# A change to a kernel

A Trainium2 kernel in raw Bass. Each change is traced through the code before it is run; then its result is given, and at the end why.

## The inputs

From the reference program:

~~~python
D_MODEL = 1024
BATCH = 1
SEQ = 512
DEPTH = 2
N_A = DEPTH // 2
N_B = DEPTH - N_A
HEAD_DIM = 64
MEM_LEN = 256
N_MEM_HEADS = 4
MEM_WIDTH = N_MEM_HEADS * HEAD_DIM
MIX_WIDTH = D_MODEL - MEM_WIDTH
CONV_CH = MIX_WIDTH
CONV_WIDTH = 31
N_FOX_HEADS = MIX_WIDTH // HEAD_DIM
D_FF = 2816
FFN_CONV_WIDTH = 3
BLOCK_Q = 128
RMS_EPS = 1e-6
LN_EPS = 1e-5
ROPE_THETA = 10000.0
N_SB_HEADS = D_MODEL // (2 * HEAD_DIM)
N_DSA_HEADS = D_MODEL // (2 * HEAD_DIM)
N_IDX_HEADS = 4
IDX_DIM = 64
DSA_TOPK_MAX = 256
N_DIFF_HEADS = D_MODEL // (2 * HEAD_DIM)
DIFF_DIM = HEAD_DIM
D_FF_2 = ((-(-8 * D_MODEL // 3)) + 255) // 256 * 256
SB_W = N_SB_HEADS * HEAD_DIM
DSA_W = N_DSA_HEADS * HEAD_DIM
EVEN_SPLITS = (SB_W, SB_W, SB_W, DSA_W, HEAD_DIM, HEAD_DIM, N_IDX_HEADS * IDX_DIM, IDX_DIM, N_IDX_HEADS)
EVEN_IN = sum(EVEN_SPLITS)
EVEN_OUT = SB_W + DSA_W
DIFF_W = N_DIFF_HEADS * 2 * DIFF_DIM
N_EVEN = (DEPTH + 1) // 2
N_ODD = DEPTH // 2
ALPHA = (2 * DEPTH) ** 0.25
def setup_inputs(seed=0):
    out = dict(first_inputs(seed))
    for name, value in second_inputs(seed + 1).items():
        if name != "x":
            out[name + "_2"] = value
    return out
def setup_inputs(seed=0):
    import zlib
    import numpy as np
    out = dict(_drawn_inputs(seed))
    spreads = {}
    factors = {'b_glu': 3.468,
     'ln_b': 3.742,
     'g_kv': 2.741,
     'g_mem': 8.0,
     'b_mod_2': 4.014,
     'lam_q1_2': 6.522,
     'lam_k1_2': 5.073,
     'lam_q2_2': 4.9,
     'lam_k2_2': 8.0,
     'subln_g_2': 22.841,
     'b_dw_f': 3.641}
    for name, (base, spread) in spreads.items():
        noise = np.random.default_rng([zlib.crc32(name.encode()), seed]).standard_normal(out[name].shape)
        drawn = base * np.exp(spread * noise) if base else spread * noise
        out[name] = jnp.asarray(drawn.astype(out[name].dtype))
    for name, factor in factors.items():
        out[name] = (out[name] * factor).astype(out[name].dtype)
    return out
~~~

## The kernel

This version passes the check below. Parts that the changes do not touch are left out, as marked.

~~~python
import itertools
import math
from contextlib import ExitStack
import concourse.bass as bass
from concourse import mybir
F32 = mybir.dt.float32
F32R = mybir.dt.float32r
B16 = mybir.dt.bfloat16
I32 = mybir.dt.int32
ACT = mybir.ActivationFunctionType
ALU = mybir.AluOpType
AX = mybir.AxisListType
P = 128
# ... lines 14 to 16 left out
QT = SEQ // P
MEM = 256
DH = 64
# ... lines 20 to 27 left out
OUT_BANK = 7
# ... lines 29 to 43 left out
MOD_STRIP = 1024
MOD_PARTS = 12
# ... lines 46 to 50 left out
def build(nc, a, out):
    ctx = ExitStack()
    with ctx:
        def sb(name, shape, dt=F32, where=ctx):
# ... lines 55 to 65 left out
        before = sb("before", [P, P])
# ... lines 67 to 81 left out
        probsT = sb("probsT", [P, 2, 2, SEQ])
        small = sb("small", [P, 128])
        eps_rms, eps_ln = small[:, 0:1], small[:, 1:2]
        neg_lam, gate_bias = small[:, 2:3], small[:, 3:4]
# ... lines 86 to 90 left out
        neg_max, row_sum, row_inv = small[:, 16:32], small[:, 32:48], small[:, 48:64]
# ... lines 92 to 113 left out
        row_of, rows = {}, 0
# ... lines 115 to 119 left out
        with ExitStack() as side:
            hH = sb("hH", [P, KD, SEQ], F32R, side)
            hL = sb("hL", [P, KD, SEQ], F32R, side)
# ... lines 123 to 140 left out
        with ExitStack() as main:
            gH = sb("gH", [P, KD, SEQ], F32R, main)
            gL = sb("gL", [P, KD, SEQ], F32R, main)
# ... lines 144 to 160 left out
            gate = sb("gate", [P, SEQ], F32, main)
# ... lines 162 to 171 left out
            chosen = sb("chosen", [P, QT, SEQ], F32, main)
# ... lines 173 to 179 left out
        ps = ctx.enter_context(nc.psum_tensor("ps", [P, 8, SEQ], F32))
# ... lines 181 to 187 left out
        def at(t, k, lo=0, hi=SEQ):
# ... lines 189 to 193 left out
            def __init__(self, name, engine):
                self.sem = ctx.enter_context(nc.semaphore(name))
                self.count = START
                self.engine = engine
                Signal.made.append(self)
# ... lines 199 to 219 left out
        scaled, normed, gate_ready = Signal("scaled", "dve"), Signal("normed", "dve"), Signal("gate_ready", "dve")
        heads_taken, rows_in = Signal("heads_taken", "act"), Signal("rows_in", "pe")
        summed, sums_in, turned_heads = Signal("summed", "pe"), Signal("sums_in", "pe"), Signal("turned_heads", "pe")
        logits_in, turned_in, value_in = Signal("logits_in", "pe"), Signal("turned_in", "pe"), Signal("value_in", "pe")
# ... lines 224 to 232 left out
        squares, roots, highs = Signal("squares", "act"), Signal("roots", "act"), Signal("highs", "act")
        swapped, gates = Signal("swapped", "act"), Signal("gates", "act")
        ff_pre, ff_silu, ff_high = Signal("ff_pre", "act"), Signal("ff_silu", "act"), Signal("ff_high", "act")
        staged, exp_in, turned_act = Signal("staged", "act"), Signal("exp_in", "act"), Signal("turned_act", "act")
# ... lines 237 to 241 left out
        parts, lows = Signal("parts", "dve"), Signal("lows", "dve")
# ... lines 243 to 262 left out
            def __init__(self, form, kt, pieces, width, tokens, gain):
                self.n, self.slot, self.part = len(Strip.made), len(Strip.made) % 2, len(Strip.made) % SLOTS
                Strip.made.append(self)
                self.form, self.kt, self.pieces, self.width, self.tokens, self.gain = form, kt, pieces, width, tokens, gain
                Strip.landed[self.slot] += 16 * len(pieces)
                self.all_landed = Strip.landed[self.slot]
                wide = -(-tokens // (2 * P)) if form == "B" else -(-width // P)
                self.tiles = [Tile(self, f) for f in range(wide)]
                self.size = kt * width
# ... lines 272 to 279 left out
            def __init__(self, strip, f):
                self.strip, self.f = strip, f
                self.bank = next(Tile.ring)
                self.slot = len(Tile.made) % 4
                Tile.made.append(self)
                self.done = tile_done.reserve(1) + 1
                self.free = bank_read[self.bank].reserve(1)
                self.read = self.free + 1
# ... lines 288 to 327 left out
            def __init__(self, form, count, kt, pieces, take, width=STRIP, tokens=SEQ, gain=None, order=None):
                self.form, self.kt, self.take = form, kt, take
                self.strips = [Strip(form, kt, pieces(s), width, tokens, gain(s) if gain else None) for s in range(count)]
                for s, st in enumerate(self.strips):
                    st.run, st.s = self, s
                loads.extend(self.strips)
                self.prepare, self.order, self.errands = None, order, no_errands
                take.attach(self)
# ... lines 336 to 413 left out
        def columns(w, lo, n, k0=0, kt=KD):
            return span(w.rearrange("(k p) c -> p k c", p=P)[:, k0:k0 + kt, :], lo, n)
        def plain(w, lo=0, k0=0, kt=KD):
# ... lines 417 to 420 left out
            def __init__(self, signal_high, signal_low, tiles, first=0):
                self.signal_high, self.signal_low, self.first, self.tiles = signal_high, signal_low, first, tiles
                self.high0, self.low0 = signal_high.reserve(tiles), signal_low.reserve(tiles)
# ... lines 424 to 460 left out
            def __init__(self, dst, scale=1.0):
                self.dst, self.scale = dst, scale
# ... lines 463 to 471 left out
            def __init__(self, dst, n=SEQ, first=0, scale=1.0):
                self.dst, self.n, self.first, self.scale = dst, n, first, scale
# ... lines 474 to 478 left out
            def __init__(self, dst, scale=lambda s: 1.0):
                self.dst, self.scale = dst, scale
# ... lines 481 to 484 left out
        class TakeValues(Take):
            def __init__(self, dst):
                self.dst = dst
# ... lines 488 to 491 left out
            def scalar_tile(self, act, tile):
                if tile.f == 0:
                    to, values = self.halves(tile)
                    act.wait_ge(tile_done.sem, tile.done)
                    act.activation(to, values, ACT.Copy).then_inc(bank_read[tile.bank].sem, 1)
            def vector_tile(self, dve, tile):
                if tile.f == 1:
                    to, values = self.halves(tile)
# ... lines 500 to 502 left out
            def __init__(self, dst, root):
                self.dst, self.root = dst, root
# ... lines 505 to 514 left out
            def __init__(self, layer):
                self.layer = layer
# ... lines 517 to 523 left out
            def __init__(self, dst, scale=lambda f: 1.0):
                self.dst, self.scale = dst, scale
# ... lines 526 to 576 left out
        class TakeResidual(Take):
            def __init__(self, gain=None, then=None, norm=None, aside=None, step0=0):
                self.gain, self.then, self.norm, self.aside, self.step0 = gain, then, norm, aside, step0
# ... lines 580 to 602 left out
            def vector_take(self, dve, s, st):
# ... lines 604 to 615 left out
                first, second = st.tiles
# ... lines 617 to 636 left out
                if self.then == "split":
                    for tile in st.tiles:
                        k = 2 * s + tile.f
                        x, mine = xT[:, k, :], hH[:, k, :].bitcast(F32)
# ... lines 641 to 646 left out
        class TakeGlu(Take):
# ... lines 648 to 650 left out
            def scalar_take(self, act, s, st):
                value, gate_in = st.tiles
# ... lines 653 to 656 left out
            def vector_take(self, dve, s, st):
                value, gate_in = st.tiles
# ... lines 659 to 687 left out
        class TakeFF(Take):
            def __init__(self, first, conv=None):
                self.first, self.conv = first, conv
# ... lines 691 to 769 left out
            def vector_plain(self, dve):
                for s, st in self.numbered():
                    gate_in, value = st.tiles
# ... lines 773 to 780 left out
            def __init__(self, first=0, tiles=KD):
                self.first, self.tiles = first, tiles
                self.gate = Gate(highs, lows, tiles, first)
# ... lines 784 to 795 left out
        def spread_quarters(pe, bank, src, row=0):
# ... lines 797 to 809 left out
            def __init__(self, take, columns=False):
                self.take, self.gate, self.columns = take, take.gate, columns
                self.summed0, self.root0 = summed.reserve(2 if columns else 1), roots.reserve(2 if columns else 1)
                self.inverted0 = inverted.reserve(1)
# ... lines 814 to 834 left out
        class NormParts(Parts):
# ... lines 836 to 871 left out
            def scalar(self, act):
# ... lines 873 to 880 left out
                for k in range(KD):
# ... lines 882 to 888 left out
                    else:
                        act.activation(xT[:, k, :], xT[:, k, :], ACT.Identity, bias=col(self.bname, self.k0 + k)
                                       ).then_inc(highs.sem, 1)
# ... lines 892 to 900 left out
            def low(self, dve, k):
                if self.modulated:
                    dve.wait_ge(plains.sem, self.plain0 + k + 1)
                    dve.tensor_tensor(hL[:, k, :], tmpA[:, k % 4, :], hH[:, k, :].bitcast(F32), ALU.subtract).then_inc(lows.sem, 1)
            def vector(self, dve):
                if self.bname:
# ... lines 907 to 918 left out
                    dve.reciprocal(quarter_std, quarter_var).then_inc(inverted.sem, 1)
                    dve.wait_ge(spread_out.sem, self.spread0 + 1)
                    self.centre(dve, 0)
                else:
                    dve.wait_ge(roots.sem, self.root0 + 1)
                    dve.reciprocal(quarter_inv, quarter_std).then_inc(inverted.sem, 1)
# ... lines 925 to 937 left out
        class Stage:
            apart = True
            def __init__(self):
                stages.append(self)
# ... lines 942 to 948 left out
            def __init__(self, prepare, *made, source=None, apart=False):
                super().__init__()
                self.prepare, self.runs, self.apart = prepare, made, apart
                self.sourceH, self.sourceL = source or (hH, hL)
                if isinstance(prepare, LateRoot):
                    made[0].prepare = prepare
# ... lines 955 to 966 left out
        class FeedForward(Stage):
            apart = False
# ... lines 969 to 1002 left out
            def __init__(self, q, k, values, out, ready, keys=SEQ, masked=True, row=None, blend=False, folded=False):
                self.folded = folded
                self.q, self.k, self.values, self.out, self.ready = q, k, values, out, ready
                self.keys, self.masked, self.row, self.blend = keys, masked, row, blend
                self.heads = 1 if blend else 2
        class PairGate:
            def __init__(self, pairs):
                self.order = [p.out for p in pairs]
                self.high0, self.low0 = highs.reserve(len(pairs)), lows.reserve(len(pairs))
            def high(self, pe, k):
                if k in self.order:
                    pe.wait_ge(highs.sem, self.high0 + self.order.index(k) + 1)
            def low(self, pe, k):
                if k in self.order:
                    pe.wait_ge(lows.sem, self.low0 + self.order.index(k) + 1)
        class Gates(Parts):
            def __init__(self, *gates):
                self.gates, self.gate = gates, self
            def high(self, pe, k):
                for g in self.gates:
                    g.high(pe, k)
            def low(self, pe, k):
# ... lines 1025 to 1037 stand in the diff
                self.gate = PairGate(pairs) if norm is None else norm.attach(pairs)
                self.taken0 = heads_taken.reserve(len(pairs)) if norm else 0
                self.before = [(bank_read[b], bank_read[b].count) for first in sets for b in (first, first + 1) if b < RING]
                self.plan(pace)
            def plan(self, pace):
                tiles = [t for run in self.fill for st in run.strips for t in st.tiles]
# ... lines 1044 to 1048 left out
                upto = pace or self.slots
                for s in range(self.slots):
# ... lines 1051 to 1053 left out
                self.copies, self.takes = [[] for _ in range(self.slots + 3)], [[] for _ in range(self.slots + 3)]
                done = 0
                for s in range(self.slots):
                    done += self.steps[s]
                    for t, end in zip(tiles, ends):
                        if done - self.steps[s] < end <= done:
                            self.copies[s + 1].append(t)
                            self.takes[s + t.strip.run.take.lag].append(t)
            def seen(self, t):
# ... lines 1063 to 1079 stand in the diff
                    lo = hh * DH
                    mm = pe.matmul(ps[:, bank + hh, 0:seen], pair.q[lo:lo + DH, qt * P:qt * P + P], pair.k[lo:lo + DH, 0:seen],
                                   start=True, stop=True)
                    if not pair.masked or pair.folded:
                        mm.then_inc(logits_in.sem, 1)
                if pair.masked and not pair.folded:
                    for hh in range(2):
                        pe.matmul(ps[:, bank + hh, seen - P:seen], ident16[:, :], causal16[:, :], start=False, stop=True,
                                  skip_group_check=True).then_inc(logits_in.sem, 1)
            def turn(self, pe, t):
                n, pair, qt = self.units[t]
                pe.wait_ge(scaled.sem, self.scaled0 + t + 1)
                for hh in range(pair.heads):
                    for k in range(self.seen(t) // P):
                        mm = pe.transpose(ps[:, self.bank(t) + hh, k * P:k * P + P], self.prob(t, hh)[:, k * P:k * P + P], ident[:, :])
                mm.then_inc(turned_in.sem, 1)
            def value(self, pe, t):
                n, pair, qt = self.units[t]
# ... lines 1098 to 1113 stand in the diff
                for run in self.fill:
                    for st in run.strips:
                        for tile in st.tiles:
                            yield from run.tile_steps(pe, tile, *self.source)
            def tensor(self, pe):
                for signal, count in self.before:
                    pe.wait_ge(signal.sem, count)
                fill, units = self.filling(pe), len(self.units)
                for s in range(self.slots):
                    half = -(-self.steps[s] // 2)
                    if s < units:
# ... lines 1125 to 1147 stand in the diff
                        for hh in range(2):
                            c = self.mine(s) + hh
                            act.wait_ge(max_in.sem, self.max0 + 2 * s + hh + 1)
# ... lines 1151 to 1162 stand in the diff
                            split_high(act, tile.strip.n + 2)
                    if self.norm:
                        self.norm.scalar_slot(act, s)
                    if self.beside:
# ... lines 1167 to 1172 stand in the diff
                    if s < units:
                        n, pair, qt = self.units[s]
                        seen, bank = self.seen(s), self.bank(s)
                        for hh in range(2):
                            c = self.mine(s) + hh
                            m = neg_max[:, c:c + 1]
                            dve.wait_ge(logits_in.sem, self.logits0 + 2 * s + hh + 1)
                            if pair.row is None:
                                dve.tensor_reduce(m, ps[:, bank + hh, 0:seen], AX.X, ALU.max, negate=True).then_inc(max_in.sem, 1)
                            else:
# ... lines 1183 to 1209 stand in the diff
                        self.beside.vector_slot(dve, s)
                if self.beside:
                    self.beside.vector_rest(dve)
# ... lines 1213 to 1226 stand in the diff
                self.norm = norm
            def high(self, pe, k):
                if k == 0:
                    pe.wait_ge(normed.sem, self.norm.normed0 + HeadNorm.FIRST)
                if k == 1:
# ... lines 1232 to 1235 left out
        class HeadNorm:
            FIRST = 6
            def attach(self, pairs):
                n = len(pairs)
# ... lines 1240 to 1242 left out
                self.heads = [range(0, self.FIRST), range(self.FIRST, n)]
# ... lines 1244 to 1247 left out
            def bank(self, n):
                return 2 * (n % 2) if n < self.FIRST else 13 - n
            def quarters(self, batch):
                return (acc, accq)[batch][:, 0:P]
            def mean(self, pe, batch):
                if batch == 0:
                    for signal, count in self.free:
                        pe.wait_ge(signal.sem, count)
                heads = self.heads[batch]
# ... lines 1257 to 1272 left out
            def take_scalar(self, act, n):
                act.activation(difQ[:, n, :], ps[:, OUT_BANK, :], ACT.Copy).then_inc(heads_taken.sem, 1)
# ... lines 1275 to 1281 left out
            def high(self, act, n):
                act.wait_ge(normed.sem, self.normed0 + n + 1)
                act.activation(gH[:, n, :], difK[:, n, :], ACT.Copy).then_inc(highs.sem, 1)
# ... lines 1285 to 1299 left out
            def invert(self, dve, batch):
                dve.wait_ge(roots.sem, self.root0 + batch + 1)
                dve.reciprocal(self.quarters(batch), self.quarters(batch)).then_inc(inverted.sem, 1)
# ... lines 1303 to 1307 left out
            def low(self, dve, n):
                dve.wait_ge(highs.sem, self.gate.high0 + n + 1)
                dve.tensor_tensor(gL[:, n, :], difK[:, n, :], gH[:, n, :].bitcast(F32), ALU.subtract).then_inc(lows.sem, 1)
# ... lines 1311 to 1329 left out
        class GateRows:
            def __init__(self, forget, mixed, first):
                self.forget, self.mixed, self.first = forget, mixed, first
            def load(self, pool):
# ... lines 1334 to 1336 left out
                for p in range(FOX // 2):
                    if p >= 2:
                        pool.wait_ge(max_in.sem, self.mixed.max0 + 8 * (self.first + p - 1))
                    for hh in range(2):
                        h = 2 * p + hh
                        pool.dma_start(gate_rows[:, p % 2, hh, :], gate_kept[h].partition_broadcast(P)).then_inc(rows_landed[p % 2], 16)
        class Tokens:
            def __init__(self, tiles, arrived, first):
                self.tiles, self.arrived, self.first = tiles, arrived, first
                self.root0, self.normed0 = roots.reserve(len(tiles)), normed.reserve(len(tiles))
# ... lines 1347 to 1353 left out
            def scale(self, dve):
                for t, (src, to) in enumerate(self.tiles):
                    c = self.first + t
                    dve.wait_ge(roots.sem, self.root0 + t + 1)
                    dve.reciprocal(tok_inv[:, c:c + 1], tok_std[:, c:c + 1])
                    dve.drain()
                    dve.tensor_scalar(to, src, tok_inv[:, c:c + 1], None, ALU.mult).then_inc(normed.sem, 1)
        class TokenGate:
            def __init__(self, tokens):
                self.tokens = tokens
                self.turned0 = turned_heads.reserve(KD)
                self.high0, self.low0 = highs.reserve(KD), lows.reserve(KD)
            def turn(self, pe, k):
                if k == 0:
                    pe.wait_ge(normed.sem, self.tokens.normed0 + QT)
                if k >= 2:
                    pe.wait_ge(lows.sem, self.low0 + k - 1)
                for t, (src, to) in enumerate(self.tokens.tiles):
                    last = pe.transpose(ps[:, 6 + k % 2, t * P:t * P + P], to[:, k * P:k * P + P], ident[:, :])
                last.then_inc(turned_heads.sem, 1)
# ... lines 1374 to 1389 left out
            def __init__(self):
                self.turned0, self.taken0 = turned_heads.reserve(KD), heads_taken.reserve(KD)
                self.turned = self.turned0 + KD
# ... lines 1393 to 1403 left out
            def __init__(self, tokens, raw_turn):
                self.tokens, self.raw_turn = tokens, raw_turn
                self.turned0 = turned_heads.reserve(KD // 2)
                self.high0, self.low0 = highs.reserve(KD // 2), lows.reserve(KD // 2)
# ... lines 1408 to 1430 left out
        class Modulation:
# ... lines 1432 to 1434 left out
            def __init__(self):
                self.summed0 = mod_summed.reserve(MOD_PARTS)
                self.formed0, self.turned0 = mod_formed.reserve(4 * MOD_PARTS), mod_turned.reserve(MOD_PARTS)
                self.rows0, self.taken0 = mod_rowed.reserve(MOD_PARTS), mod_taken.reserve(MOD_PARTS)
            def load(self, pool, first, parts):
                for n in range(first * KD, (first + parts) * KD):
# ... lines 1441 to 1443 left out
                    layer, lo = p // (MOD_PARTS // 2), p % (MOD_PARTS // 2) * MOD_STRIP
# ... lines 1445 to 1469 left out
            def turn(self, pe, p):
                pe.wait_ge(mod_rowed.sem, self.rows0 + p + 1)
                for c in range(self.TURNS):
                    last = pe.transpose(ps[:, self.BANK, c * P:c * P + P], mod_rows[:, c * P:c * P + P], ident[:, :])
                last.then_inc(mod_turned.sem, 1)
# ... lines 1475 to 1489 left out
            def __init__(self, modulation, first, parts):
                self.modulation, self.first, self.parts = modulation, first, parts
                self.adds, self.forms, self.turns, self.settles, self.biases = {}, {}, {}, {}, set()
# ... lines 1493 to 1550 left out
            def bank(self, j):
                return 7 - (j - self.BY_PE[0]) % 2
# ... lines 1553 to 1602 left out
            def __init__(self, conv):
                self.conv, self.gate = conv, Gate(highs, lows, NCONV)
                self.free = [(bank_read[b], bank_read[b].count) for b in range(2)]
                self.sums0, self.square0, self.summed0 = sums_in.reserve(1), squares.reserve(NCONV + 1), summed.reserve(NCONV)
                self.root0, self.part0 = roots.reserve(1), parts.reserve(NCONV)
                self.mean0, self.spread0, self.inverted0 = means.reserve(1), spread_out.reserve(2), inverted.reserve(1)
                self.plain0 = plains.reserve(NCONV)
# ... lines 1610 to 1671 left out
            def __init__(self, norm, pairs):
                self.norm, self.pairs, self.gate = norm, pairs, self
# ... lines 1674 to 1688 left out
            def __init__(self, glu, q_mem, mem):
                super().__init__()
                self.glu, self.q_mem, self.mem = glu, q_mem, mem
                self.x_tokens = Tokens([(tok_x[:, t, :], tok_n[t]) for t in range(QT)], x_in, 0)
                self.mem_tokens = Tokens([(tok_mem[t], tok_mem[t]) for t in range(2)], mem_in, QT)
                self.gate = TokenGate(self.x_tokens)
                self.raw_turn = RawTurn()
                self.mem_turn = MemTurn(self.mem_tokens, self.raw_turn)
                self.conv = Conv()
                self.norm = None
# ... lines 1699 to 1822 left out
            def __init__(self):
                self.ready0, self.made0 = angles_in.reserve(1), tables_made.reserve(1)
# ... lines 1825 to 1874 left out
        class Choose:
# ... lines 1876 to 1885 left out
            def tensor(self, pe, st):
                i = self.order[st.n]
                if i == 2:
# ... lines 1889 to 1893 left out
                    for n in (1, 2):
                        pe.wait_ge(rotated.sem, self.sparse.turned0 + n + 1)
                for n in self.scored_in.get(i, ()):
                    h, qt = self.units[n]
# ... lines 1898 to 1900 left out
                    lo, seen = h % 2 * DH, (qt + 1) * P
                    pe.matmul(ps[:, 6 + n % 2, 0:seen], ixQ[lo:lo + DH, h // 2, qt * P:qt * P + P], spK[lo:lo + DH, 1, 0:seen],
                              start=True, stop=True).then_inc(index_in.sem, 1)
            def scalar(self, act, st):
# ... lines 1905 to 1913 left out
                for n in self.scored_in.get(i, ()):
                    h, qt = self.units[n]
                    seen = (qt + 1) * P
                    act.wait_ge(index_in.sem, self.index0 + n + 1)
                    act.wait_ge(scored.sem, self.used0 + n - 3)
                    act.activation(angle[:, n % 4, 0:seen], ps[:, 6 + n % 2, 0:seen], ACT.Relu, scale=SCALE).then_inc(relus.sem, 1)
            def vector(self, dve, st):
# ... lines 1921 to 1924 left out
                for n in self.scored_in.get(i, ()):
                    h, qt = self.units[n]
                    seen = (qt + 1) * P
                    dve.wait_ge(relus.sem, self.relu0 + n + 1)
                    weight, to = spV[:, qt, DH + h:DH + h + 1], chosen[:, qt, 0:seen]
                    if h == 0:
                        dve.tensor_scalar(to, angle[:, n % 4, 0:seen], weight, None, ALU.mult).then_inc(scored.sem, 1)
                    else:
                        dve.scalar_tensor_tensor(to, angle[:, n % 4, 0:seen], weight, to, ALU.mult, ALU.add).then_inc(scored.sem, 1)
                    if qt == QT - 1:
                        dve.drain()
                if i == 3:
                    for qt in range(1, QT):
                        mine = chosen[:, qt, qt * P:qt * P + P]
                        dve.tensor_tensor(mine, mine, causal[:, :], ALU.add)
                    dve.drain()
                for _ in range(self.rounds_in.get(i, 0)):
                    self.round(dve)
            def round(self, dve):
                for qt in range(1, QT):
                    dve.max(top8[:, qt - 1, :], chosen[:, qt, 0:(qt + 1) * P])
                dve.drain()
                for qt in range(1, QT):
                    t = chosen[:, qt, 0:(qt + 1) * P]
                    dve.match_replace(t, top8[:, qt - 1, :], t, TAKEN)
                dve.drain()
            def rounds(self, dve, count):
                for _ in range(min(count, self.rounds_left)):
                    self.round(dve)
                self.rounds_left -= min(count, self.rounds_left)
            def finish(self, dve):
# ... lines 1956 to 1961 stand in the diff
            PAIRS = 4
            def __init__(self, choose, runs):
                super().__init__()
                self.choose, self.runs = choose, runs
                self.free = {b: (bank_read[b], bank_read[b].count) for b in range(RING)}
                n = 2 * self.PAIRS
                self.z0, self.keep0, self.suffix0 = stick_z.reserve(n), stick_keep.reserve(n), stick_suffix.reserve(n)
                self.sum0, self.wt0, self.pv0 = stick_sum.reserve(2 * n), stick_wt.reserve(2 * n), stick_pv.reserve(self.PAIRS)
                self.gate = Gate(highs, lows, self.PAIRS)
            def z(self, h):
                return ps[:, 3 * h:3 * h + 3, :].rearrange("p b n -> p (b n)")
            def bank(self, i):
                return 7 - i % 2
# ... lines 1975 to 1978 left out
            def logits(self, pe, i):
# ... lines 1980 to 1982 left out
                for k, f in self.FIRST.items():
# ... lines 1984 to 1989 left out
                    for h in range(2):
                        lo = h * DH
# ... lines 1992 to 1997 left out
            def sums(self, pe, i, h):
                z, kept, later = self.z(h), keep[:, h, :], suffix[:, h, :]
# ... lines 2000 to 2006 left out
                add(z[:, 2 * P:4 * P], neg_ones, later[:, 0:2 * P]).then_inc(stick_sum.sem, 1)
# ... lines 2008 to 2011 left out
                add(z[:, one + 2 * P:one + 3 * P], neg_ones, later[:, 2 * P:3 * P]).then_inc(stick_sum.sem, 1)
            def values(self, pe, i):
                pe.wait_ge(stick_wt.sem, self.wt0 + 4 * i + 3)
                if i == 0:
                    self.taken(pe, self.runs[2])
                    pe.wait_ge(relus.sem, self.choose.relu0 + len(self.choose.units))
                if i >= 2:
                    pe.wait_ge(lows.sem, self.gate.low0 + i - 1)
                for k in range(QT):
# ... lines 2021 to 2023 left out
                    for h in range(2):
                        lo = i * P + h * DH
# ... lines 2026 to 2036 left out
            def take_high(self, act, i):
                act.wait_ge(stick_pv.sem, self.pv0 + i + 1)
                act.activation(gH[:, i, :], ps[:, self.bank(i), :], ACT.Copy).then_inc(highs.sem, 1)
            def scalar(self, act):
                fetch_table(act, ACT.Softplus)
                for i in range(self.PAIRS):
# ... lines 2043 to 2048 left out
                    for h in range(2):
                        for part, (lo, hi) in enumerate(((0, SEQ), (SEQ, 1280))):
                            act.wait_ge(stick_sum.sem, self.sum0 + 4 * i + 2 * h + part + 1)
                            act.activation(stick_w[:, h, lo:hi], self.z(h)[:, lo:hi], ACT.Exp).then_inc(stick_wt.sem, 1)
# ... lines 2053 to 2055 left out
            def add_later(self, dve, i, h):
                kept, later = keep[:, h, :], suffix[:, h, :]
# ... lines 2058 to 2064 left out
            def take_low(self, dve, i):
                dve.wait_ge(highs.sem, self.gate.high0 + i + 1)
                dve.tensor_tensor(gL[:, i, :], ps[:, self.bank(i), :], gH[:, i, :].bitcast(F32), ALU.subtract).then_inc(lows.sem, 1)
# ... lines 2068 to 2077 left out
        class Output(Stage):
            apart = False
            def __init__(self, norm):
                super().__init__()
                self.norm = norm
                self.turn0, self.act0, self.dve0 = turned_heads.reserve(KD), turned_act.reserve(QT), turned_dve.reserve(QT)
            def tensor(self, pe):
                self.norm.tensor(pe)
                for n in range(KD):
                    h, t = n // QT, n % QT
                    if n >= 4:
                        pe.wait_ge(turned_act.sem, self.act0 + (n - 3) // 2)
# ... lines 2090 to 2095 left out
            def scalar(self, act):
                self.norm.scalar(act)
                for n in range(1, KD, 2):
                    h, t = n // QT, n % QT
                    act.wait_ge(turned_heads.sem, self.turn0 + n + 1)
                    act.activation(tok_out[:, t, h * 512:h * 512 + 512], ps[:, n % 4, :], ACT.Copy).then_inc(turned_act.sem, 1)
# ... lines 2102 to 2107 left out
            def store(self, sp):
                for n in range(KD):
                    h, t = n // QT, n % QT
                    if n % 2:
                        sp.wait_ge(turned_act.sem, self.act0 + n // 2 + 1)
# ... lines 2113 to 2134 left out
        opening.norm = ConvNorm(opening.conv)
        mem_mixed.before.append((conv_begun, opening.conv.begun0 + NCONV))
        heads = (gH, gL)
# ... lines 2138 to 2179 left out
        mixed = Mixed([mem_pair(q_mem1[:, p, :], 1, p, 6 + p, made(ahead, 0, p)) for p in range(2)] + [fox_pair(p) for p in range(6)],
                      (3, 5), (rest,), pace=22, values_ready=fox_values_ready)
        rows, fox_mixed = GateRows(forget.take, mixed, 2), mixed
# ... lines 2183 to 2206 left out
        for run in even_runs:
            run.errands = choose
        stick = Stick(choose, stick_runs)
        def sparse_pair(p):
            return Pair(spQ[:, p, :], spK[:, 0, :], lambda k, hh: spV[:, k, 0:DH], 4 + p,
                        both(made(sparse_q, p // 2, p % 2), sparse_run.take.keys_ready), row="chosen", folded=True)
# ... lines 2213 to 2219 stand in the diff
        gated_ff(0, residual, last)
        w_o = a["w_in_odd_2"][0]
        def strip_pairs(first):
            return lambda s: pairs_of(w_o, 0, w_o, D)(first + s)
        def dif_take(first):
            return TakeRope(lambda s, f: (difK if f else difQ)[:, first + s, :], lambda f: 1.0 if f else SCALE)
# ... lines 2226 to 2230 left out
        def dif_row(p):
            def row(dve, hh, qt):
                if p == hh == qt == 0:
# ... lines 2234 to 2246 left out
        mixed = Mixed([dif_pair(p) for p in range(8)], (3, 5), (rest,), pace=24, values_ready=dif_values_ready, norm=HeadNorm())
# ... lines 2248 to 2275 left out
        def _(pool):
# ... lines 2277 to 2308 left out
            pool.wait_ge(value_in.sem, fox_mixed.value0 + len(fox_mixed.units))
            pool.wait_ge(max_in.sem, fox_mixed.max0 + 2 * len(fox_mixed.units))
# ... lines 2311 to 2362 left out
~~~

## The check

Each version is built for the chip and then run in the instruction-level simulator with its race detector on. The run must end, and the outputs must be finite and agree with the reference within bounds. A version can fail by a data race, a semaphore race, a deadlock, NaN or inf, wrong values, a read of memory that it has not written, or a refusal by the build. The simulator fills memory that was never written with NaN and refuses most reads of bytes that still belong to an earlier tile.

## Change 1, to the kernel above

~~~diff
--- before.py
+++ after.py
@@ -1025,13 +1025,20 @@
                 for g in self.gates:
                     g.low(pe, k)
         class Mixed(Stage):
-            def __init__(self, pairs, sets, fill=(), pace=None, values_ready=None, apart=False, source=(hH, hL), norm=None, beside=None):
+            def __init__(self, pairs, sets, fill=(), pace=None, values_ready=None, apart=False, source=(hH, hL), norm=None, beside=None,
+                         deep=None, deep_sets=None, outs=None, first_use=()):
                 super().__init__()
                 self.pairs, self.sets, self.fill, self.apart, self.source = pairs, sets, fill, apart, source
                 self.values_ready, self.norm, self.beside = values_ready, norm, beside
                 self.units = [(n, pair, qt) for n, pair in enumerate(pairs) for qt in range(QT)]
                 n = len(self.units)
-                self.slots = n + 3
+                self.deep, self.outs, self.first_use = n if deep is None else deep, outs or [OUT_BANK] * len(pairs), dict(first_use)
+                self.banks = [(sets if t < self.deep else deep_sets)[t % len(sets if t < self.deep else deep_sets)] for t in range(n)]
+                self.buffers = list(sets) + [b for b in deep_sets or () if b not in sets]
+                lags = [1 if t >= self.deep else 0 for t in range(n)]
+                self.slots = n + 3 + lags[-1]
+                self.scaled_at, self.turned_at, self.valued_at, self.taken_at = [[[t for t in range(n) if t + later + lags[t] == s]
+                                                                                  for s in range(self.slots + 2)] for later in (0, 1, 2, 3)]
                 self.logits0, self.max0, self.exp0 = logits_in.reserve(2 * n), max_in.reserve(2 * n), exp_in.reserve(2 * n)
                 self.scaled0, self.turned0, self.tact0 = scaled.reserve(n), turned_in.reserve(n), turned_act.reserve(n)
                 self.value0 = value_in.reserve(n)
@@ -1063,17 +1070,23 @@
                 n, pair, qt = self.units[t]
                 return (qt + 1) * P if pair.masked else pair.keys
             def bank(self, t):
-                return self.sets[t % len(self.sets)]
+                return self.banks[t]
+            def out(self, n):
+                return ps[:, self.outs[n], :]
             def prob(self, t, hh):
-                u = t % len(self.sets)
+                u = self.buffers.index(self.banks[t])
                 return tmpB[:, 2 * u + hh, :] if u < 2 else tmpA[:, hh, :]
             def mine(self, t):
                 return 2 * (t % 8)
             def logits(self, pe, t):
                 n, pair, qt = self.units[t]
                 seen, bank = self.seen(t), self.bank(t)
-                if t >= len(self.sets):
-                    pe.wait_ge(turned_act.sem, self.tact0 + t - len(self.sets) + 1)
+                used = [e for e in range(t) if self.banks[e] == bank]
+                if used:
+                    pe.wait_ge(turned_act.sem, self.tact0 + used[-1] + 1)
+                else:
+                    for signal, count in self.first_use.get(bank, ()):
+                        pe.wait_ge(signal.sem, count)
                 if qt == 0:
                     pair.ready(pe)
                 for hh in range(2):
@@ -1098,16 +1111,20 @@
                 pe.wait_ge(turned_act.sem, self.tact0 + t + 1)
                 if t == 0 and self.values_ready:
                     self.values_ready(pe)
-                if qt == 0 and n:
-                    if self.norm is None:
-                        pe.wait_ge(lows.sem, self.gate.low0 + n)
+                if qt == 0:
+                    used = [e for e in range(n) if self.outs[e] == self.outs[n]]
+                    if not used:
+                        for signal, count in self.first_use.get(self.outs[n], ()):
+                            pe.wait_ge(signal.sem, count)
+                    elif self.norm is None:
+                        pe.wait_ge(lows.sem, self.gate.low0 + used[-1] + 1)
                     else:
                         pe.wait_ge(heads_taken.sem, self.taken0 + n)
                 blocks = self.seen(t) // P
                 for k in range(blocks):
                     for hh in range(pair.heads):
                         lo, rows = (0, P) if pair.blend else (hh * DH, DH)
-                        mm = pe.matmul(ps[lo:lo + rows, OUT_BANK, qt * P:qt * P + P], pair.values(k, hh),
+                        mm = pe.matmul(self.out(n)[lo:lo + rows, qt * P:qt * P + P], pair.values(k, hh),
                                        probsT[:, t % 2, hh, k * P:k * P + P], start=(k == 0), stop=(k == blocks - 1))
                 mm.then_inc(value_in.sem, 1)
             def filling(self, pe):
@@ -1125,23 +1142,34 @@
                         self.logits(pe, s)
                     for _ in range(half):
                         next(fill)
-                    if 1 <= s <= units:
-                        self.turn(pe, s - 1)
-                    if 2 <= s <= units + 1:
-                        self.value(pe, s - 2)
+                    for t in self.turned_at[s]:
+                        self.turn(pe, t)
+                    for t in self.valued_at[s]:
+                        self.value(pe, t)
                     for _ in range(self.steps[s] - half):
                         next(fill)
                     if self.norm:
                         self.norm.tensor_slot(pe, s)
                     if self.beside:
                         self.beside.tensor_slot(pe, s)
+                if self.norm is None and self.outs[-2] != OUT_BANK:
+                    pe.wait_ge(lows.sem, self.gate.low0 + len(self.pairs) - 1)
                 if self.beside:
                     self.beside.tensor_rest(pe)
+            def copy_turned(self, act, t):
+                heads, seen, bank = self.units[t][1].heads, self.seen(t), self.bank(t)
+                act.wait_ge(turned_in.sem, self.turned0 + t + 1)
+                act.wait_ge(value_in.sem, self.value0 + t - 1)
+                act.activation(probsT[:, t % 2, 0:heads, 0:seen], ps[:, bank:bank + heads, 0:seen], ACT.Copy).then_inc(turned_act.sem, 1)
             def scalar(self, act):
                 units = len(self.units)
                 for s in range(self.slots + 1):
-                    if 3 <= s <= units + 2 and self.units[s - 3][2] == QT - 1:
-                        self.take_scalar(act, self.units[s - 3][0])
+                    for t in self.taken_at[s]:
+                        if self.units[t][2] == QT - 1:
+                            self.take_scalar(act, self.units[t][0])
+                    for t in self.turned_at[s]:
+                        if t >= self.deep:
+                            self.copy_turned(act, t)
                     if s < units:
                         n, pair, qt = self.units[s]
                         seen, bank = self.seen(s), self.bank(s)
@@ -1151,12 +1179,9 @@
                             to = self.prob(s, hh)[:, 0:seen]
                             act.activation(to, ps[:, bank + hh, 0:seen] if pair.row is None else to, ACT.Exp, bias=neg_max[:, c:c + 1],
                                            scale=1.0 if pair.row is None else -1.0, accum_out=row_sum[:, c:c + 1]).then_inc(exp_in.sem, 1)
-                    if 1 <= s <= units:
-                        t = s - 1
-                        heads, seen, bank = self.units[t][1].heads, self.seen(t), self.bank(t)
-                        act.wait_ge(turned_in.sem, self.turned0 + t + 1)
-                        act.wait_ge(value_in.sem, self.value0 + t - 1)
-                        act.activation(probsT[:, t % 2, 0:heads, 0:seen], ps[:, bank:bank + heads, 0:seen], ACT.Copy).then_inc(turned_act.sem, 1)
+                    for t in self.turned_at[s]:
+                        if t < self.deep:
+                            self.copy_turned(act, t)
                     for tile in self.copies[s]:
                         tile.strip.run.take.scalar_tile(act, tile)
                         if tile is tile.strip.tiles[-1]:
@@ -1167,6 +1192,22 @@
                         self.beside.scalar_slot(act, s)
                 if self.beside:
                     self.beside.scalar_rest(act)
+            def scale(self, dve, t):
+                n, pair, qt = self.units[t]
+                seen = self.seen(t)
+                c = self.mine(t)
+                first, second = self.prob(t, 0)[:, 0:seen], self.prob(t, 1)[:, 0:seen]
+                inv = row_inv[:, c:c + 2]
+                dve.wait_ge(exp_in.sem, self.exp0 + 2 * t + 2)
+                dve.reciprocal(inv, row_sum[:, c:c + 2])
+                dve.drain()
+                if pair.blend:
+                    dve.tensor_scalar(second, second, inv[:, 1:2], neg_lam, ALU.mult, ALU.mult)
+                    dve.drain()
+                    dve.scalar_tensor_tensor(first, first, inv[:, 0:1], second, ALU.mult, ALU.add).then_inc(scaled.sem, 1)
+                else:
+                    dve.tensor_scalar(first, first, inv[:, 0:1], None, ALU.mult)
+                    dve.tensor_scalar(second, second, inv[:, 1:2], None, ALU.mult).then_inc(scaled.sem, 1)
             def vector(self, dve):
                 units = len(self.units)
                 for s in range(self.slots + 1):
@@ -1183,27 +1224,16 @@
                                 row = chosen[:, qt, 0:seen] if pair.row == "chosen" else pair.row(dve, hh, qt)[:, 0:seen]
                                 dve.tensor_tensor_reduce(out=self.prob(s, hh)[:, 0:seen], in0=ps[:, bank + hh, 0:seen], in1=row, scale=-1.0,
                                                          scalar=-LOWEST, op0=ALU.add, op1=ALU.min, accum_out=m).then_inc(max_in.sem, 1)
-                    if 3 <= s <= units + 2 and self.units[s - 3][2] == QT - 1:
-                        self.take_vector(dve, self.units[s - 3][0])
+                    for t in self.taken_at[s]:
+                        if self.units[t][2] == QT - 1:
+                            self.take_vector(dve, self.units[t][0])
                     for tile in self.takes[s]:
                         tile.strip.run.take.vector_tile(dve, tile)
                     for tile in self.copies[s - 1] if s else ():
                         if tile is tile.strip.tiles[-1]:
                             split_low(dve, tile.strip.n + 2)
-                    if s < units:
-                        c = self.mine(s)
-                        first, second = self.prob(s, 0)[:, 0:seen], self.prob(s, 1)[:, 0:seen]
-                        inv = row_inv[:, c:c + 2]
-                        dve.wait_ge(exp_in.sem, self.exp0 + 2 * s + 2)
-                        dve.reciprocal(inv, row_sum[:, c:c + 2])
-                        dve.drain()
-                        if pair.blend:
-                            dve.tensor_scalar(second, second, inv[:, 1:2], neg_lam, ALU.mult, ALU.mult)
-                            dve.drain()
-                            dve.scalar_tensor_tensor(first, first, inv[:, 0:1], second, ALU.mult, ALU.add).then_inc(scaled.sem, 1)
-                        else:
-                            dve.tensor_scalar(first, first, inv[:, 0:1], None, ALU.mult)
-                            dve.tensor_scalar(second, second, inv[:, 1:2], None, ALU.mult).then_inc(scaled.sem, 1)
+                    for t in self.scaled_at[s]:
+                        self.scale(dve, t)
                     if self.norm:
                         self.norm.vector_slot(dve, s)
                     if self.beside:
@@ -1213,14 +1243,14 @@
             def take_scalar(self, act, n):
                 act.wait_ge(value_in.sem, self.value0 + QT * n + QT)
                 if self.norm is None:
-                    act.activation(gH[:, self.pairs[n].out, :], ps[:, OUT_BANK, :], ACT.Copy).then_inc(highs.sem, 1)
+                    act.activation(gH[:, self.pairs[n].out, :], self.out(n), ACT.Copy).then_inc(highs.sem, 1)
                 else:
                     self.norm.take_scalar(act, n)
             def take_vector(self, dve, n):
                 if self.norm is None:
                     k = self.pairs[n].out
                     dve.wait_ge(highs.sem, self.gate.high0 + n + 1)
-                    dve.tensor_tensor(gL[:, k, :], ps[:, OUT_BANK, :], gH[:, k, :].bitcast(F32), ALU.subtract).then_inc(lows.sem, 1)
+                    dve.tensor_tensor(gL[:, k, :], self.out(n), gH[:, k, :].bitcast(F32), ALU.subtract).then_inc(lows.sem, 1)
         class NormGate(PairGate):
             def __init__(self, norm, pairs):
                 super().__init__(pairs)
@@ -1956,6 +1986,7 @@
                 for qt in range(1, QT):
                     t = chosen[:, qt, 0:(qt + 1) * P]
                     dve.tensor_scalar(t, t, LOWEST, MASKED, ALU.is_gt, ALU.mult)
+                dve.drain()
         class Stick(Stage):
             apart = False
             FIRST = {0: 0, 1: 512, 3: 896, 2: 1024}
@@ -2213,7 +2244,8 @@
         def sparse_values_ready(pe):
             pe.wait_ge(sparse_values.sem, choose.values0 + 1)
             pe.wait_ge(lows.sem, stick.gate.low0 + 3)
-        mixed = Mixed([sparse_pair(p) for p in range(4)], (1, 3, 5), values_ready=sparse_values_ready)
+        mixed = Mixed([sparse_pair(p) for p in range(4)], (1, 3, 5), values_ready=sparse_values_ready, deep=0, deep_sets=(1, 3, 5),
+                      outs=[0, OUT_BANK, 0, OUT_BANK], first_use={5: [(lows, stick.gate.low0 + stick.PAIRS)]})
         mixed.before.append((stick_wt, stick.wt0 + 4 * stick.PAIRS))
         residual, last = TakeResidual(modulate(0, 2), "sums"), TakeResidual(modulate(0, 5), "sums")
         Products(Gates(stick.gate, mixed.gate), Run("A", 4, KD, plain(a["w_out_even_2"][0]), residual), source=heads)
~~~

### Trace

1. Hunks in order.
- `Mixed.__init__`: adds `deep`, `deep_sets`, `outs`, `first_use`; derives `banks`, `buffers`, `lags`, `slots` and four slot tables.
- `bank`, `out`, `prob`, `logits`: PSUM bank per unit, tmpB/tmpA buffer per unit, waits on `turned_act` or on `first_use`.
- `value`: output bank per pair, with waits on `lows` or `heads_taken`.
- `tensor`: turn and value are driven by the tables; a closing wait on `lows` is added.
- `scalar`: `copy_turned` runs before the exponentials for deep units, after them otherwise.
- `vector`: scaling moves into `scale`, driven by `scaled_at`.
- Takes: read `self.out(n)`.
- `Choose.finish`: one `dve.drain()`.
- Sparse `Mixed`: `deep=0`, `deep_sets=(1, 3, 5)`, `outs` 0, 7, 0, 7, and a first use of bank 5.

2. Do the other `Mixed` stages change? With `deep` None, `self.deep` is n and every lag is 0, so `slots` is n+3. The tables give scale at t, turn at t+1, value at t+2 and take at t+3, as the removed conditions did. `used[-1]` is t - len(sets), so the wait count is again `tact0 + t - len(sets) + 1`. `buffers` equals `sets`, so `u` is t % len(sets). All `outs` are bank 7, so `used[-1] + 1` is n. With a norm the wait is still `taken0 + n` for n at least 1. On ACT the copy stays after the exponentials. These stages are unchanged. `outs[-2]` needs two pairs; the printed lists of 4 and 8 have them. The list that builds `mem_mixed` is left out.

3. Sparse tables: n = 16, every lag 1, `slots` = 20. Scale is at t+1, turn at t+2, value at t+3, take at t+4. For t = 15 these are 16, 17, 18 and 19. PE walks slots 0 to 19, ACT and DVE 0 to 20, and the tables have 22 entries. Every unit is served and no index overruns. With no fill, `copies` and `takes` stay empty.

4. Can the queues wait in a circle? Middle trip s = 8:
- PE: logits(8), turn(6), value(5).
- ACT: take of unit 4 (not qt 3, skipped), `copy_turned(6)`, exp(8).
- DVE: max(8), then scale(7).

logits(8) needs `turned_act` of unit 5, the last user of its bank; ACT issues that in slot 7. That copy needs turn(5), PE slot 7, which needs scale(5), DVE slot 6. It also needs `value0 + 4`, that is values 0 to 3; value(3) was in PE slot 6. scale(7) needs exp(7), ACT slot 7. Each dependency points to an earlier slot, or within slot 8 runs PE to DVE max to ACT exp. On ACT, copy(6) needs turn(6), which on PE follows logits(8); of this stage's signals, that needs only copy(5). No cycle.

First trips: PE does logits(0), logits(1), logits(2), then turn(0). scale(0) is in DVE slot 1 after max(1), and needs exp(0) from ACT slot 0. In the tail, slot 18 only drains value(15). It closes.

5. Are probability buffers overwritten early? Units 0, 1, 2 take tmpB[0:2], tmpB[2:4], tmpA[0:2]; unit 3 returns to the first. max(3) writes there after logits(3), which waited for `turned_act` of unit 0, after its transposes. In the new order max(1) precedes scale(0), so does an older reader of tmpB[2:4] lose its ordering? `mixed.before` waits for `stick_wt.sem` at `wt0 + 16`, so ACT is past its stick exponentials; what remains printed there is `take_high`, which reads PSUM. Older PE reads stand before logits(1) on that queue, and the Trainium skill's TensorE page states that matmuls start and complete in program order. No printed line gives another reader.

6. probsT: `copy_turned(t)` writes half t % 2 and waits for `value0 + t - 1`, so value(t-2), its last reader, is done. value(t) waits for `tact0 + t + 1`. The eight-deep `mine` columns are reused at t+8. exp(8) follows max(8), which on DVE follows scale(6), well past scale(0).

7. Bank 6 at first use. Stick pair 3 leaves its values in bank 7 - 3 % 2 = 6, read by `take_high` and `take_low`. logits(2) writes banks 5 and 6. Previously turn(0) preceded logits(2) and carried DVE order through `scaled`; now turn(0) comes after. Is the reading still covered? `first_use={5: [(lows, stick.gate.low0 + stick.PAIRS)]}` waits for four lows, so `take_low(3)` is done, and it had waited on `highs` of pair 3, covering ACT too. DVE gives that increment in the stick stage, needing only earlier PE values, so it arrives.

8. Output banks. Pair 0's value in bank 0 has no own first use. Bank 0 was stick `z(0)`, whose exponentials are counted by the `stick_wt` wait at the head of `tensor`: 4 per pair, 4 pairs, 16. Pair 1 uses bank 7, last held by stick pair 2. `sparse_values_ready` runs at t = 0 and waits for `low0 + 3`, pairs 0 to 2, so bank 7 is free. Pair 2 returns to bank 0 and waits for `low0 + 1`; pair 3 waits for `low0 + 2`. Those count the takes of pairs 0 and 1, since DVE increments in pair order. `take_vector` waits for `highs` first, so ACT and DVE never read the output bank together.

9. After the stage, bank 0 may be a ring bank, and its `bank_read` does not count pair 2's take. The added `pe.wait_ge(lows.sem, self.gate.low0 + len(self.pairs) - 1)` waits for three lows, covering pair 2 (unit 11, taken in slot 15). Pair 3 ends in bank 7, outside the printed ring use of banks 0 to 5. Banks 1 to 6 were last read by copies 13 to 15, waited for by values 13 to 15.

10. DVE read after write. `finish` writes `chosen` for qt 1 to 3. max(1) reads `chosen[:, 1]`; scale(0), whose drain once lay between, now follows max(1). The Trainium skill's VectorE page warns that issue order alone does not make such a read safe. The added `dve.drain()` at the end of `finish` covers it. Inside `scale`, the drain between `reciprocal` and the scalar operands is kept. max(s) and scale(s-1) use different buffers and columns.

11. Operands. `self.out(n)` is `ps[:, bank, :]`, sliced again as `self.z(h)[:, lo:hi]` is. Each value matmul writes at most 128 columns of one bank, at partitions 0 or 64. The two heads lie in different quadrants, so their interleaved start flags do not clear one another, per the Trainium skill's PSUM page. `scale` gets its `seen` from `self.seen(t)`, not from the loop's unit.

12. Weighing: no fault is found. The riskiest new access is logits(2) into bank 6 ahead of turn(0), closed by the `first_use` wait for all four stick lows; next is bank 0 after the stage, closed by the final `lows` wait. The residual doubt lies in left-out stages. The forecast is that the version passes.

Verdict before the run: it passes the check (chance of passing: 88 in 100).

### Result

The version passed the check.

## Why change 1 passed

A near version failed with a data race:

~~~text
RaceCondition: Single-core race (core 0)
READ(chosen) without proper synchronization with prior op WRITE(chosen) which is DVE instruction #1437, but this READ is only synchronized with DVE instructions through #1436.
Prior Instruction I-19883 : DVE TensorScalarPtr out=[dt.float32@chosen_set+512:[[2048, 128], [1, 256]]] in=[dt.float32@chosen_set+512:[[2048, 128], [1, 256]], -300000000000000000000000000000000000000, -1267650600228229400000000000000] op0=AluOpType.is_gt reverse0=False op1=AluOpType.mult reverse1=False apply_transpose=False is_tensor_scalar_addr=False is_scalar_tensor_tensor=False is_tensor_tensor_scan=False negate_second_output=False 
[cut]
~~~

From that version to this one:

~~~diff
--- before.py
+++ after.py
@@ -1987,4 +1987,5 @@
                     t = chosen[:, qt, 0:(qt + 1) * P]
                     dve.tensor_scalar(t, t, LOWEST, MASKED, ALU.is_gt, ALU.mult)
+                dve.drain()
         class Stick(Stage):
             apart = False
~~~

The easiest place to break is the DVE hand-over of `chosen`. `Choose.finish` rewrites `chosen[:, qt, 0:(qt + 1) * P]` for qt 1 to 3. In the sparse `Mixed`, the read with `row="chosen"` in slot 1 takes `chosen[:, 1, 0:256]`. Unit 0 reads row 0, which `finish` does not write.

Before the change, scale(0) ran in slot 0, so its `dve.drain()` stood between `finish` and that read. Now `deep=0` gives every unit a lag of 1, and scale(0) runs in slot 1 after max(1). The new `dve.drain()` after the loop in `finish` replaces the lost one.

The near version lacks only that line. Its message names the write at `chosen_set+512`, 256 wide, which is row 1, as DVE instruction #1437, with the read synchronized only through #1436. The reader is cut off; likely it is max(1) on DVE.

The deciding rule, from the message, is that this read must be synchronized with the prior write. The Trainium skill's VectorE page also denies that same-engine order makes a read after write safe. It measures, though, that one intervening DVE op removes the staleness, and the row 2 and row 3 writes intervene here. The page and the message therefore differ; the near version on a chip is not run.

The trace in hindsight. Step 10 decided it: it saw that max(1) now precedes scale(0), "whose drain once lay between", and closed the gap by the drain in `finish`, which the near version's message confirms. 

Step 9 partly rests on a left-out line, since the value of `RING` is not printed. Step 5 rests on "No printed line gives another reader". The pass settles both for the simulator only, as it does the `first_use` wait for bank 6 in step 7.

To carry over. When a change delays a block that contains a `drain()`, list the same-engine reads that now come before it, and check that another drain, or a wait that covers the write, separates each from the writes it reads.
